# Gated dilated-attention and pooling layer with output projection and layer norm

A Trainium2 kernel in raw Bass, and a series of changes to it. Each change is traced through the code, then its result is given.

The kernel runs 161 weight chunks: three arrive with the input in pieces, and the sync engine streams the rest through the three slots of `w_raw`. The Scalar engine copies each chunk into `w_hi`, the Vector engine writes the remainder into `w_lo` (the last chunk goes to `last_hi` and `last_lo`), and PE multiplies both parts. `hi_split` and `lo_split` count two halves per chunk, and `chunk_done` tells the Scalar engine when a ring slot is free again. Eight head steps use 96 chunks, one chunk holds the pool map, the `B_STEPS` loop takes 48 for the gates and merge, and 16 form the output projection. At the end the Vector engine adds the residual and normalises blocks of `res`, which the sync engine stores as `out_ready` rises.

## The inputs

The reference program's inputs, by name, type and shape:

~~~text
x: float32 [1, 256, 2048]
w_in: float32 [1, 2048, 16384]
b_gate: float32 [1, 4096]
w_pool: float32 [1, 4, 256, 256]
pool_scale: float32 [1, 1024]
w_proj_attn: float32 [1, 1024, 2048]
w_proj_pool: float32 [1, 1024, 2048]
w_out: float32 [1, 2048, 2048]
ln_gamma: float32 [1, 2048]
ln_beta: float32 [1, 2048]
~~~

## The kernel

This version passes the check below. Parts that the changes do not touch are left out, as marked.

~~~python
from contextlib import ExitStack
import numpy as np
import concourse.bass as bass
from concourse import mybir
F32 = mybir.dt.float32
F32R = mybir.dt.float32r
ALU = mybir.AluOpType
ACT = mybir.ActivationFunctionType
P = 128
SEQ = 256
D_MODEL = 2048
HEADS = 8
HEAD_DIM = 128
DILATED = ((128, 1), (512, 4), (2048, 16))
GROUPS = len(DILATED)
POOL_WINDOWS = (2, 4, 8, 16)
POOL_GROUP = 256
POOL_WIDTH = D_MODEL // 2
POOL_TILES = POOL_WIDTH // P
POOL_STEPS = 4
POOL_COEFS = POOL_STEPS + 1
LN_EPS = 1e-5
ALPHA = 2.0 ** 0.25
SCALE = HEAD_DIM ** -0.5
NEG_INF = -1e30
TT = SEQ // P
KT = D_MODEL // P
OT = D_MODEL // P
HALF = KT // 2
CHUNK = KT * P
RING = 3
AHEAD = 2
WARM_UP = 8
KEEP_UP = 10
PIECES = tuple((k, k + 2) for k in range(0, KT, 2))
ABREAST = RING
SIDE_BY_SIDE = 6
BY_CHUNK = 3
APART = (ABREAST - 1, ABREAST)
PIECE_COLS = SEQ + ABREAST * P
A_STEPS = HEADS
B_STEPS, B_CHUNKS = 4, 12
QK, V_GROUP, V_CHUNKS, V_TILES = 2 * GROUPS, 4, 4, 6
A_BANKED = QK + 3
def groups_by(h):
    return -(-GROUPS * (h + 1) // V_GROUP)
def has_values(h):
    return groups_by(h) > groups_by(h - 1)
def a_chunks(h):
    return A_BANKED + V_CHUNKS * has_values(h)
def z_attn_at(h):
    return QK + V_CHUNKS if has_values(h) else QK + 2
def u_pool_at(h):
    return z_attn_at(h) + 1 if has_values(h) else QK
def z_pool_at(h):
    return u_pool_at(h) + 1
def turns_at(h):
    return z_attn_at(h) - 1
START = [sum(a_chunks(h) for h in range(before)) for before in range(A_STEPS + 1)]
POOL_MAP = START[A_STEPS]
BANKED = [A_BANKED * h + (j if j < QK else max(j - (a_chunks(h) - A_BANKED), QK))
          for h in range(A_STEPS) for j in range(a_chunks(h))]
def value_runs(group):
    first = group * V_GROUP % V_TILES
    fits = min(V_GROUP, V_TILES - first)
    runs = [(0, first, fits)] + ([(fits, 0, V_GROUP - fits)] if fits < V_GROUP else [])
    return [tuple(P * tile for tile in run) for run in runs]
B_FIRST = POOL_MAP + 1
C_FIRST = B_FIRST + B_STEPS * B_CHUNKS
CHUNKS = C_FIRST + OT
BLOCK = 512
ROWS = 5
BLOCKS = D_MODEL // BLOCK
BLOCK_CHUNKS = OT // BLOCKS
BLOCK_KT = KT // BLOCK_CHUNKS
FROM = 1
SCORES_AFTER, SOFTMAX_SUM = QK, QK + 1
VALUE_PARTS = [TT * sum(len(value_runs(g)) for g in range(before)) for before in range(groups_by(A_STEPS - 1) + 1)]
KEYS = SEQ + (GROUPS - 1) * P
PT_BANKS = 2
PAD = 16
LINE = 512
FIRST_TOGETHER, A_TOGETHER, B_TOGETHER = 2, 1, 1
assert all(dilation % TT == 0 for _, dilation in DILATED[1:])
TOKENS = np.arange(SEQ).reshape(P, TT).T.reshape(-1)
def banked(n, j):
    c = n + j
    return BANKED[c] if c < POOL_MAP else A_STEPS * A_BANKED + c - B_FIRST
def bank_of(n, j):
    c = n + j
    return BANKED[c] % 2 if c < POOL_MAP else c % 2
def banked_per(n):
    return B_CHUNKS
def layer_kernel(nc, first_d, x_d, stream_d, bias_d, scale_d, gamma_d, rows_d, row_kind_d, ident_d, mask_d,
                 coef_d, inv_d, beta_d, out_d):
    with ExitStack() as ctx:
        def sem(name):
            return ctx.enter_context(nc.semaphore(name))
        def psum(name, shape):
            return ctx.enter_context(nc.psum_tensor(name, shape, F32))
        arena = ctx.enter_context(nc.sbuf_tensor("arena", [P, 206 * 256], F32))
        del arena
        base = nc.sbuf_base - 206 * 1024
        base = (base + 31) // 32 * 32
        def place(at, items):
            made = []
            for name, shape, dt in items:
                made.append(nc.alloc_sbuf_tensor_at(name, [P] + shape, dt, offset=at))
                at += 4 * int(np.prod(shape))
            return at, made
        at, (xt, w_raw, w_hi, w_lo, ident, coef, gate_bias, half_bias, pool_scale,
             nmax, smax, den, rden, stats, mv, rstd, shift_parts, shift,
             row_kind) = place(base, [
                 ("xt", [KT, 2, SEQ], F32R),
                 ("w_raw", [RING, CHUNK], F32), ("w_hi", [RING, CHUNK], F32R),
                 ("w_lo", [RING, CHUNK], F32R), ("ident", [P], F32),
                 ("coef", [POOL_TILES * POOL_COEFS], F32), ("gate_bias", [2 * OT], F32),
                 ("half_bias", [2 * OT], F32), ("pool_scale", [POOL_TILES], F32),
                 ("nmax", [8], F32), ("smax", [8], F32), ("den", [8], F32), ("rden", [8], F32),
                 ("stats", [TT, 2 * BLOCKS, 6], F32), ("mv", [TT, 8], F32), ("rstd", [8], F32),
                 ("shift_parts", [TT, 8], F32), ("shift", [8], F32),
                 ("row_kind", [8], F32)])
        at_ya = at + (base - at) % LINE
        skew = LINE - (at_ya - at)
        at, (ya,) = place(at_ya, [("ya", [HEADS, 2, SEQ], F32R)])
        at_p = at
        at, (p_hi, p_lo) = place(at_p, [("p_hi", [POOL_TILES, SEQ], F32R),
                                        ("p_lo", [POOL_TILES, SEQ], F32R)])
        at_szp = at + skew
        at, (szp, corr, gate_f, th_gate, gate, mixed_f, sum_f) = place(at_szp, [
            ("szp", [POOL_TILES, SEQ], F32), ("corr", [2, SEQ], F32), ("gate_f", [2, SEQ], F32),
# ... lines 132 to 147 left out
        end_b, (yp, merged) = place(at_phase + (base - at_phase) % LINE, [
            ("yp", [POOL_TILES, 2, SEQ], F32R), ("merged", [OT, 2, SEQ], F32R)])
        _, (yp_f,) = place(end_b - 2 * 2 * SEQ * 4, [("yp_f", [2, 2 * SEQ], F32)])
        _, (res,) = place(at_p, [("res", [TT, D_MODEL], F32)])
        _, (gamma, rows) = place(at_ya, [("gamma", [D_MODEL], F32), ("rows", [D_MODEL], F32)])
        _, (rows_hi, rows_signed) = place(at_phase, [
            ("rows_hi", [D_MODEL], F32), ("rows_signed", [D_MODEL], F32)])
        _, (shift_rows, row_parts) = place(at_szp, [
            ("shift_rows", [TT, P], F32R), ("row_parts", [D_MODEL], F32R)])
        _, (last_hi, last_lo, beta, shifted) = place(base, [
            ("last_hi", [CHUNK], F32R), ("last_lo", [CHUNK], F32R), ("beta", [D_MODEL], F32),
            ("shifted", [2, BLOCK], F32)])
        _, (corr_pair, pair_f) = place(at_szp, [("corr_pair", [2, SEQ], F32), ("pair_f", [2, SEQ], F32)])
        assert max(end_a, end_b) <= nc.sbuf_usable_end, (end_a, end_b, nc.sbuf_usable_end)
        proj_ps = psum("proj_ps", [P, 2, 512])
        attn_ps = psum("attn_ps", [P, 4 * 512])
        value_ps = psum("value_ps", [P, 512])
        mixed_ps = psum("mixed_ps", [P, 512])
        v_ps = (attn_ps[:, 1536:1536 + V_GROUP * P], value_ps[:, 0:V_GROUP * P])
        proj_pair = attn_ps[:, 0:1024].rearrange("p (b c) -> p b c", b=2)
        def block_sum(c, t):
            return (value_ps, mixed_ps)[t] if c % 2 == 0 else attn_ps[:, (2 + t) * 512:(3 + t) * 512]
        HALF_BLOCK = BLOCK // 2
        def last_sum(h):
            return attn_ps[:, 3 * 512:3 * 512 + HALF_BLOCK] if h == 0 else mixed_ps[:, 0:HALF_BLOCK]
        def norm_shift(c):
            return attn_ps[:, c * 512:(c + 1) * 512] if c < 2 else proj_ps[:, c - 2, :]
        piece_landed = [sem(f"piece_landed{q}") for q in range(len(PIECES))]
        consts_landed = sem("consts_landed")
        tail_landed = sem("tail_landed")
        piece_hi_done = sem("piece_hi_done")
        piece_lo_done = sem("piece_lo_done")
        raw_landed = [sem(f"raw_landed{s}") for s in range(RING)]
        zeros_ready = sem("zeros_ready")
        x_hi_done = sem("x_hi_done")
        x_lo_done = sem("x_lo_done")
        hi_split = sem("hi_split")
        lo_split = sem("lo_split")
        chunk_done = sem("chunk_done")
        act_evac = sem("act_evac")
        tanh_done = sem("tanh_done")
        proj_free = sem("proj_free")
        bias_ready = sem("bias_ready")
        qk_split = sem("qk_split")
        scores_ready = sem("scores_ready")
        max_ready = sem("max_ready")
        exp_done = sem("exp_done")
        probs_ready = sem("probs_ready")
# ... lines 196 to 211 left out
        last_rows_done = sem("last_rows_done")
        rows_added = sem("rows_added")
        rows_split = sem("rows_split")
        row_turned = sem("row_turned")
        shift_rows_ready = sem("shift_rows_ready")
        norm_shift_ready = sem("norm_shift_ready")
        vec = sem("vec")
        var_ready = sem("var_ready")
        std_ready = sem("std_ready")
        shift_ready = sem("shift_ready")
        out_ready = sem("out_ready")
        out_landed = sem("out_landed")
        N_CONSTS = 6
        CONSTS = 16 * N_CONSTS
        block = ctx.enter_context(nc.Block())
        def piece_cols(q):
            return slice(PIECES[q][0] * P, PIECES[q][1] * P)
        def piece_raw(q):
            return first_raw[:, PIECES[q][0] * PIECE_COLS:PIECES[q][1] * PIECE_COLS]
        def piece_x(q):
            before, upto = PIECES[q]
            return piece_raw(q)[:, 0:(upto - before) * SEQ].rearrange("p (k s) -> p k s", s=SEQ)
        def piece_w(q):
            before, upto = PIECES[q]
            return piece_raw(q)[:, (upto - before) * SEQ:(upto - before) * PIECE_COLS].rearrange(
                "p (n c) -> p n c", n=ABREAST)
        def parts_of(q):
            return [slice(n, n + 1) for n in range(ABREAST)] if q < BY_CHUNK else [slice(0, ABREAST)]
        def x_parts_of(q):
            before, upto = PIECES[q]
            return [slice(k, k + 1) for k in range(before, upto)] if q == 0 else [slice(before, upto)]
        def x_parts_done(k):
            q = k // (PIECES[0][1] - PIECES[0][0])
            return k + 1 if q == 0 else PIECES[0][1] + q
        def parts_done(n, q):
            return q * ABREAST + n + 1 if q < BY_CHUNK else BY_CHUNK * (ABREAST - 1) + q + 1
        def apart(j):
            return attn_ps[:, (j - APART[0]) * 512:(j - APART[0] + 1) * 512]
        def landed(eng, n, j, i, per):
            eng.wait_ge(raw_landed[(n + j) % RING], 16 * ((n + j) // RING) + i * (16 * per // RING))
        @block.sync
        def _(sp):
            def load(slot, chunk):
                sp.dma_start(w_raw[:, slot, :], stream_d[chunk, :, :]).then_inc(raw_landed[slot], 16)
            for q, (before, upto) in enumerate(PIECES):
                lies = slice(P * before * PIECE_COLS, P * upto * PIECE_COLS)
                sp.dma_start(piece_raw(q), first_d[lies].rearrange("(p c) -> p c", p=P)).then_inc(piece_landed[q], 16)
            for slot in range(RING):
                load(slot, RING + slot)
            for dst, src in ((mask[:, :, :], mask_d), (ident[:, :], ident_d), (coef[:, :], coef_d),
                             (gate_bias[:, :], bias_d), (pool_scale[:, :], scale_d), (inv[:, :, :], inv_d)):
                sp.dma_start(dst, src).then_inc(consts_landed, 16)
            whole = (CHUNKS - RING) // RING
            with sp.Fori(1, whole) as i:
                for j in range(RING):
                    sp.wait_ge(lo_split, i * (2 * RING) + 2 * (j + 1))
                    sp.dma_start(w_raw[:, j, :],
                                 stream_d[bass.ds(i * RING + (RING + j), 1), :, :]
                                 .rearrange("a p n -> (a p) n")).then_inc(raw_landed[j], 16)
            for n in range(RING * (whole + 1), CHUNKS):
                sp.wait_ge(lo_split, 2 * (n - RING + 1))
                load(n % RING, n)
            for n in range(TT * BLOCKS):
                sp.wait_ge(out_ready, n + 1)
                t, cols = n // BLOCKS, slice(n % BLOCKS * BLOCK, (n % BLOCKS + 1) * BLOCK)
                sp.dma_start(out_d[t, :, cols], res[:, t, cols]).then_inc(out_landed, 16)
            sp.wait_ge(out_landed, 16 * TT * BLOCKS)
        @block.tensor
        def _(pe):
            mm, turn = nc.tensor.matmul, nc.tensor.transpose
            def product(out, a_hi, a_lo, b_hi, b_lo, first=True, last=True):
                mm(out, a_hi, b_hi, start=first, stop=False)
                mm(out, a_hi, b_lo, start=False, stop=False)
                return mm(out, a_lo, b_hi, start=False, stop=last)
            def k_tiles(slot, ks, moving, lo_count=None):
                for k in ks:
                    bank, tile, first, last = moving(k)
                    mm(bank, w_hi[:, slot, k * P:(k + 1) * P], tile.rearrange("p a s -> p (a s)"),
                       start=first, stop=False)
                if lo_count is not None:
                    pe.wait_ge(lo_split, lo_count)
                for k in ks:
                    bank, tile, first, last = moving(k)
                    done = mm(bank[:, SEQ:2 * SEQ], w_lo[:, slot, k * P:(k + 1) * P], tile[:, 0, :],
                              start=False, stop=last)
                return done
            def chunk(n, j, i, per, moving, together=A_TOGETHER, between=None):
                slot = (n + j) % RING
                for half in range(2):
                    count = 2 * (n + j) + half + 1 + i * (2 * per)
                    pe.wait_ge(hi_split if together > 1 else lo_split, count)
                    for k in range(half * HALF, (half + 1) * HALF, together):
                        lo_first = together > 1 and k == half * HALF
                        done = k_tiles(slot, range(k, k + together), moving, count if lo_first else None)
                    if half == 0 and between is not None:
                        between()
                done.then_inc(chunk_done, 1)
            def next_bank(n, j, i):
                pe.wait_ge(proj_free, FROM + banked(n, j) + i * banked_per(n))
            def from_x(bank):
                return lambda k: (proj_ps[:, bank, :], xt[:, k, :, :], k == 0, k == KT - 1)
            def first_bank(n):
                return apart(n) if n in APART else proj_ps[:, n, :]
            def first_part(n, q):
                bank, ks = first_bank(n), range(*PIECES[q])
                pe.wait_ge(piece_hi_done, parts_done(n, q))
                for k in ks:
                    pe.wait_ge(x_lo_done, x_parts_done(k))
                    mm(bank, w_hi[:, n, k * P:(k + 1) * P], xt[:, k, :, :].rearrange("p a s -> p (a s)"),
                       start=(k == 0), stop=False)
                pe.wait_ge(piece_lo_done, parts_done(n, q))
                for k in ks:
                    done = mm(bank[:, SEQ:2 * SEQ], w_lo[:, n, k * P:(k + 1) * P], xt[:, k, 0, :],
                              start=False, stop=(k == KT - 1))
                return done
            def first_chunks():
                for q in range(SIDE_BY_SIDE):
                    for n in range(ABREAST):
                        first_part(n, q)
                for n in range(ABREAST):
                    for q in range(SIDE_BY_SIDE, len(PIECES)):
                        done = first_part(n, q)
                    done.then_inc(chunk_done, 1)
# ... lines 335 to 441 left out
            def from_y(k):
                bank, kk = k // HALF, k % HALF
                return (attn_ps[:, bank * 512:(bank + 1) * 512], (ya, yp)[bank][:, kk, :, :],
                        kk == 0, kk == HALF - 1)
# ... lines 446 to 456 left out
            def out_weights(n, part):
                return (last_hi, last_lo)[part][:, :] if n == CHUNKS - 1 else (w_hi, w_lo)[part][:, n % RING, :]
            def out_products(n, kk, t):
                c, k = (n - C_FIRST) // BLOCK_CHUNKS, (n - C_FIRST) % BLOCK_CHUNKS * BLOCK_KT + kk
                cols, tokens = slice(kk * BLOCK, (kk + 1) * BLOCK), slice(t * P, (t + 1) * P)
                if k == 0 and c >= 2:
                    pe.wait_ge(rows_added, TT * (c - 2) + t + 1)
                return product(block_sum(c, t)[:, :], merged[:, k, 0, tokens], merged[:, k, 1, tokens],
                               out_weights(n, 0)[:, cols], out_weights(n, 1)[:, cols], k == 0, k == KT - 1)
            pe.wait_ge(merged_split, OT - 1)
            for n in range(C_FIRST, CHUNKS - BLOCK_CHUNKS):
                if n == C_FIRST + BLOCK_CHUNKS - 1:
                    pe.wait_ge(merged_split, OT)
                for kk in range(BLOCK_KT):
                    if kk % 2 == 0:
                        pe.wait_ge(lo_split, 2 * n + kk // 2 + 1)
                    for t in range(TT):
                        done = out_products(n, kk, t)
                done.then_inc(chunk_done, 1)
            for n in range(CHUNKS - BLOCK_CHUNKS, CHUNKS):
                for kk in range(BLOCK_KT):
                    if kk % 2 == 0:
                        pe.wait_ge(lo_split, 2 * n + kk // 2 + 1)
                    done = out_products(n, kk, 0)
            done.then_inc(first_rows_done, 1)
# ... lines 482 to 486 left out
                    done = product(last_sum(h), merged[:, k, 0, P:SEQ], merged[:, k, 1, P:SEQ],
                                   out_weights(n, 0)[:, cols], out_weights(n, 1)[:, cols], k == 0, k == KT - 1)
                done.then_inc(last_rows_done, 1)
            for _ in range(KEEP_UP):
                mm(value_ps[:, :], merged[:, 0, 0, P:SEQ], last_hi[:, 0:BLOCK], start=True, stop=True)
            pe.wait_ge(shift_ready, 1)
            turn(value_ps[0:ROWS, 0:P], shift_parts[:, 1, 0:ROWS], ident[:, :]).then_inc(row_turned, 1)
            pe.wait_ge(rows_split, 1)
            pe.wait_ge(shift_rows_ready, 1)
            for c in range(1, BLOCKS):
                mm(norm_shift(c)[:, :], shift_rows[0:ROWS, 1, :], row_parts[0:ROWS, c * BLOCK:(c + 1) * BLOCK],
                   start=True, stop=True).then_inc(norm_shift_ready, 1)
        @block.scalar
        def _(act):
            activation = nc.scalar.activation
            def hi_part(slot, half):
                cols = slice(half * HALF * P, (half + 1) * HALF * P)
                activation(w_hi[:, slot, cols], w_raw[:, slot, cols], ACT.Copy).then_inc(hi_split, 1)
            def split_hi(n, j, i, per):
                landed(act, n, j, i, per)
                if n or j >= RING or per:
                    act.wait_ge(chunk_done, FROM + n + j - AHEAD + i * per)
                for half in range(2):
                    hi_part((n + j) % RING, half)
            def correction(n, j, i, per, pair=False, own_bank=False):
                act.wait_ge(chunk_done, FROM + n + j + 1 + i * per)
                if pair:
                    act.wait_ge(proj_free, FROM + banked(n, j) - 2 + i * banked_per(n))
                    activation(corr_pair[:, :, :], proj_pair[:, :, SEQ:2 * SEQ], ACT.Copy).then_inc(act_evac, 1)
                else:
                    b = bank_of(n, j)
                    source = (apart(n + j) if own_bank else proj_ps[:, b, :])[:, SEQ:2 * SEQ]
                    activation(corr[:, b, :], source, ACT.Copy).then_inc(act_evac, 1)
                act.wait_ge(proj_free, FROM + banked(n, j) + i * banked_per(n))
            for q, (before, upto) in enumerate(PIECES):
                act.wait_ge(piece_landed[q], 16)
                for k in x_parts_of(q):
                    activation(xt[:, k, 0, :], piece_x(q)[:, k.start - before:k.stop - before, :],
                               ACT.Copy).then_inc(x_hi_done, 1)
                for n in parts_of(q):
                    activation(w_hi[:, n, piece_cols(q)], piece_w(q)[:, n, :], ACT.Copy).then_inc(piece_hi_done, 1)
            act.sem_inc(hi_split, 2 * ABREAST)
            def exp_probs(i):
                act.wait_ge(max_ready, i + 1)
                for t in range(TT):
                    activation(s_sb[:, t, :], s_sb[:, t, :], ACT.Exp, bias=nmax[:, t:t + 1], scale=SCALE,
                               accum_out=den[:, t:t + 1]).then_inc(exp_done, 1)
            def v_hi_parts(i):
                act.wait_ge(chunk_done, FROM + START[i] + z_attn_at(i))
                for t in range(TT):
                    for source, dst, width in value_runs(groups_by(i) - 1):
                        activation(v_hi[:, t, dst:dst + width], v_ps[t][:, source:source + width],
                                   ACT.Copy).then_inc(v_hi_done, 1)
            def pt_hi_parts(i):
                for b in range(PT_BANKS):
                    act.wait_ge(pt_ready, i * PT_BANKS + b + 1)
                    activation(pt[:, b, 0, :], attn_ps[:, b * 512:(b + 1) * 512],
                               ACT.Copy).then_inc(pt_hi_done, 1)
# ... lines 545 to 561 left out
            def mix_correction(i):
                act.wait_ge(mixed_ready, i + 1)
                activation(mixed_corr[:, :], mixed_ps[:, SEQ:2 * SEQ], ACT.Copy).then_inc(mixed_corr_done, 1)
            for i in range(A_STEPS - 1):
# ... lines 566 to 568 left out
            split_hi(POOL_MAP, AHEAD, 0, 0)
            act.wait_ge(chunk_done, FROM + POOL_MAP + 1)
            act.dma_start(res[:, :, :], x_d).then_inc(tail_landed, 16)
            mix_correction(A_STEPS - 1)
            for g in range(POOL_TILES // 2):
                act.wait_ge(yp_f_ready, g + 1)
                activation(yp[:, 2 * g:2 * g + 2, 0, :],
                           yp_f[:, g % 2, :].rearrange("p (m s) -> p m s", m=2), ACT.Copy).then_inc(yp_hi_done, 1)
            act.wait_ge(bias_ready, 1)
            with act.Fori(0, B_STEPS) as i:
                for j in range(B_CHUNKS):
                    split_hi(B_FIRST, j + AHEAD, i, B_CHUNKS)
                    correction(B_FIRST, j, i, B_CHUNKS, pair=j % 3 == 2)
                    if j % 3 < 2:
                        act.wait_ge(proj_free, FROM + banked(B_FIRST, j) + 1 + i * B_CHUNKS)
                        activation(th_gate[:, j % 3, :], gate_f[:, j % 3, :], ACT.Tanh,
                                   bias=half_bias[:, bass.ds(i * 4 + ((j % 3) * OT + j // 3), 1)],
                                   scale=0.5).then_inc(tanh_done, 1)
            act.wait_ge(chunk_done, FROM + C_FIRST)
            act.dma_start(gamma[:, :], gamma_d).then_inc(tail_landed, 16)
            act.dma_start(beta[:, :], beta_d).then_inc(tail_landed, 16)
            act.dma_start(rows[0:ROWS, :], rows_d).then_inc(tail_landed, 16)
            act.dma_start(row_kind[0:ROWS, 0:2], row_kind_d).then_inc(tail_landed, 16)
            whole = (OT - AHEAD) // RING
            with act.Fori(0, whole) as i:
                for j in range(RING):
                    split_hi(C_FIRST, j + AHEAD, i, RING)
            for e in range(whole * RING + AHEAD, OT - 1):
                split_hi(C_FIRST, e, 0, 0)
            landed(act, CHUNKS - 1, 0, 0, 0)
            for half in range(2):
                cols = slice(half * HALF * P, (half + 1) * HALF * P)
                activation(last_hi[:, cols], w_raw[:, (CHUNKS - 1) % RING, cols], ACT.Copy).then_inc(hi_split, 1)
            activation(rstd[:, 4:5], ident[:, 0:1], ACT.Sqrt)
            for t in range(TT):
                act.wait_ge(var_ready, t + 1)
                activation(rstd[:, t:t + 1], mv[:, t, 2:3], ACT.Sqrt).then_inc(std_ready, 1)
            act.wait_ge(row_turned, 1)
            activation(shift_rows[0:ROWS, 1, :], value_ps[0:ROWS, 0:P], ACT.Copy).then_inc(shift_rows_ready, 1)
        @block.vector
        def _(dve):
            tt, ts = nc.vector.tensor_tensor, nc.vector.tensor_scalar
            stt, copy = nc.vector.scalar_tensor_tensor, nc.vector.tensor_copy
            class Chain:
                count, per, i = 0, 0, 0
                def ready(self):
                    dve.wait_ge(vec, self.count + (self.i * self.per if self.per else 0))
                def add(self, ins):
                    ins.then_inc(vec, 1)
                    self.count += 1
                def link(self, ins):
                    self.add(ins)
                    self.ready()
            chain = Chain()
            for counted in (proj_free, pt_split, v_split, mixed_free):
                dve.sem_inc(counted, FROM)
            def lo_part(slot, half):
                cols = slice(half * HALF * P, (half + 1) * HALF * P)
                tt(w_lo[:, slot, cols], w_raw[:, slot, cols], w_hi[:, slot, cols].bitcast(F32),
                   ALU.subtract).then_inc(lo_split, 1)
            def split_lo(n, j, i, per):
                slot = (n + j) % RING
                for half in range(2):
                    dve.wait_ge(hi_split, 2 * (n + j) + half + 1 + i * (2 * per))
                    lo_part(slot, half)
            def halves_summed(dst, n, j, i, own_bank=False):
                dve.wait_ge(act_evac, banked(n, j) + 1 + i * banked_per(n))
                source = (apart(n + j) if own_bank else proj_ps[:, bank_of(n, j), :])[:, 0:SEQ]
                tt(dst, source, corr[:, bank_of(n, j), :], ALU.add).then_inc(proj_free, 1)
            def freed(n, j, i):
                dve.wait_ge(proj_free, FROM + banked(n, j) + 1 + i * banked_per(n))
            nc.vector.memset(zeros[:, :].bitcast(F32), 0.0).then_inc(zeros_ready, 1)
            for q, (before, upto) in enumerate(PIECES):
                for k in x_parts_of(q):
                    dve.wait_ge(x_hi_done, x_parts_done(k.stop - 1))
                    tt(xt[:, k, 1, :], piece_x(q)[:, k.start - before:k.stop - before, :],
                       xt[:, k, 0, :].bitcast(F32), ALU.subtract).then_inc(x_lo_done, 1)
                for n in parts_of(q):
                    dve.wait_ge(piece_hi_done, parts_done(n.stop - 1, q))
                    tt(w_lo[:, n, piece_cols(q)], piece_w(q)[:, n, :],
                       w_hi[:, n, piece_cols(q)].bitcast(F32), ALU.subtract).then_inc(piece_lo_done, 1)
            dve.sem_inc(lo_split, 2 * ABREAST)
            for pad in (u_pad, pool_a, pool_b):
                chain.add(nc.vector.memset(pad[:, 0:PAD], 0.0))
            chain.ready()
            def sigmoid(z, count, i, per):
                dve.wait_ge(tanh_done, count + i * per)
                chain.link(ts(gate[:, z, :], th_gate[:, z, :], 0.5, 0.5, ALU.mult, ALU.add))
            def masked_max(i):
# ... lines 658 to 675 left out
            def normalise(i):
                dve.wait_ge(exp_done, i * 2 + 2)
                chain.link(nc.vector.reciprocal(rden[:, 0:2], den[:, 0:2]))
                for t in range(TT):
                    ts(s_sb[:, t, :], s_sb[:, t, :], rden[:, t:t + 1], None, ALU.mult).then_inc(probs_ready, 1)
# ... lines 681 to 696 left out
            def in_halves(row):
                return row.rearrange("p (n a) -> p a n", a=TT)
            def tile_of(t, tile):
                return t[:, bass.ds(tile, 1), :].rearrange("p a s -> p (a s)")
            def split(src, parts, tile, signal):
                both = parts[:, bass.ds(tile, 1), :, :].rearrange("p a b s -> p (a b) s")
                chain.link(copy(both[:, 0, :], src))
                tt(both[:, 1, :], src, both[:, 0, :].bitcast(F32), ALU.subtract).then_inc(signal, 1)
            def pt_lo_parts(i):
                for b in range(PT_BANKS):
                    dve.wait_ge(pt_hi_done, i * PT_BANKS + b + 1)
                    tt(pt[:, b, 1, :], attn_ps[:, b * 512:(b + 1) * 512],
                       pt[:, b, 0, :].bitcast(F32), ALU.subtract).then_inc(pt_split, 1)
            def v_lo_parts(i):
                group = groups_by(i) - 1
                runs = value_runs(group)
                for t in range(TT):
                    dve.wait_ge(v_hi_done, VALUE_PARTS[group] + (t + 1) * len(runs))
                    for source, dst, width in runs:
                        tt(v_lo[:, t, dst:dst + width], v_ps[t][:, source:source + width],
                           v_hi[:, t, dst:dst + width].bitcast(F32), ALU.subtract).then_inc(v_split, 1)
            def head(i, first):
                z_attn, u_pool, z_pool = z_attn_at(i), u_pool_at(i), z_pool_at(i)
                for j in range(a_chunks(i)):
# ... lines 721 to 746 left out
                    if j == u_pool:
                        dve.wait_ge(act_evac, banked(n, 0) + 1)
                        main, rest = (row.rearrange("p (a n) -> p a n", a=TT)
                                      for row in (proj_ps[:, bank_of(n, 0), 0:SEQ], corr[:, bank_of(n, 0), :]))
                        tt(in_halves(u_pad[:, PAD:PAD + SEQ]), main, rest, ALU.add).then_inc(proj_free, 1)
                    if j == z_pool:
                        halves_summed(gate_f[:, 1, :], n, 0, 0)
# ... lines 754 to 757 left out
            def gated_mix(i):
                dve.wait_ge(mixed_corr_done, i + 1)
                tt(mixed_f[:, :], mixed_ps[:, 0:SEQ], mixed_corr[:, :], ALU.add).then_inc(mixed_free, 1)
                dve.wait_ge(mixed_free, FROM + i + 1)
                chain.link(tt(mixed_f[:, :], mixed_f[:, :], silu_za[:, :], ALU.mult))
                split(mixed_f[:, :], ya, i, y_split)
# ... lines 764 to 767 left out
            split_lo(POOL_MAP, AHEAD, 0, 0)
            ts(half_bias[:, :], gate_bias[:, :], 0.5, None, ALU.mult).then_inc(bias_ready, 1)
            gated_mix(A_STEPS - 1)
            chain.per = 0
            for g in range(POOL_TILES // 2):
# ... lines 773 to 778 left out
                tt(yp_f[:, g % 2, :], attn_ps[:, g * 512:(g + 1) * 512],
                   szp[:, 2 * g:2 * g + 2, :].rearrange("p a s -> p (a s)"), ALU.mult).then_inc(yp_f_ready, 1)
                if g % 2 == 1:
                    for b in (g - 1, g):
                        dve.wait_ge(yp_hi_done, b + 1)
                        tt(yp[:, 2 * b:2 * b + 2, 1, :], yp_f[:, b % 2, :].rearrange("p (m s) -> p m s", m=2),
                           yp[:, 2 * b:2 * b + 2, 0, :].bitcast(F32), ALU.subtract).then_inc(yp_split, 1)
            per_b = 4 * 5
            start_b = chain.count
            with dve.Fori(0, B_STEPS) as i:
                chain.i, chain.per = i, per_b
                for j in range(B_CHUNKS):
                    split_lo(B_FIRST, j + AHEAD, i, B_CHUNKS)
                    tanhs = 2 * A_STEPS + j // 3 * 2
                    if j % 3 < 2:
                        if j % 3 == 1:
                            sigmoid(0, tanhs + 1, i, 2 * B_STEPS)
                        halves_summed(gate_f[:, j % 3, :], B_FIRST, j, i)
                    else:
                        sigmoid(1, tanhs + 2, i, 2 * B_STEPS)
                        dve.wait_ge(act_evac, banked(B_FIRST, j) + 1 + i * B_CHUNKS)
                        tt(pair_f[:, :, :], proj_pair[:, :, 0:SEQ], corr_pair[:, :, :],
                           ALU.add).then_inc(proj_free, 1)
# ... lines 802 to 806 left out
            chain.count, chain.per = start_b + per_b * B_STEPS, 0
            def add_rows(c, t):
                at = res[:, t, c * BLOCK:(c + 1) * BLOCK]
                stt(out=at, in0=at, scalar=ALPHA, in1=block_sum(c, t)[:, :],
                    op0=ALU.mult, op1=ALU.add).then_inc(rows_added, 1)
            def statistics(c, t):
                dve.wait_ge(rows_added, TT * c + t + 1)
                chain.add(nc.vector.bn_stats(stats[:, t, c, :], res[:, t, c * BLOCK:(c + 1) * BLOCK]))
            def times_gamma(c, t):
                at = res[:, t, c * BLOCK:(c + 1) * BLOCK]
                chain.add(tt(at, at, gamma[:, c * BLOCK:(c + 1) * BLOCK], ALU.mult))
            def last_half(h):
                cols = slice((BLOCKS - 1) * BLOCK + h * HALF_BLOCK, (BLOCKS - 1) * BLOCK + (h + 1) * HALF_BLOCK)
                at = res[:, 1, cols]
                dve.wait_ge(last_rows_done, h + 1)
                stt(out=at, in0=at, scalar=ALPHA, in1=last_sum(h), op0=ALU.mult, op1=ALU.add).then_inc(rows_added, 1)
                dve.wait_ge(rows_added, TT * (BLOCKS - 1) + 1 + h + 1)
                chain.add(nc.vector.bn_stats(stats[:, 1, BLOCKS - 1 + h, :], at))
                if h == 1:
                    variance(1)
                chain.ready()
                chain.add(tt(at, at, gamma[:, cols], ALU.mult))
            def variance(t):
                chain.ready()
                chain.link(nc.vector.bn_aggr(mv[:, t, 0:2], stats[:, t, 0:BLOCKS + t, :].rearrange("p a s -> p (a s)")))
                ts(mv[:, t, 2:3], mv[:, t, 1:2], LN_EPS, None, ALU.add).then_inc(var_ready, 1)
            def token_rstd(t):
                dve.wait_ge(std_ready, t + 1)
                chain.add(nc.vector.reciprocal(rstd[:, 2 + t:3 + t], rstd[:, t:t + 1]))
            def token_shift(t, parts):
                chain.ready()
                for out in (shift[:, t:t + 1], shift_parts[:, t, 0:1].bitcast(F32R),
                            shift_parts[:, t, 1:2].bitcast(F32R))[0:3 if parts else 1]:
                    chain.add(stt(out=out, in0=mv[:, t, 0:1], scalar=-1.0, in1=rstd[:, 2 + t:3 + t],
                                  op0=ALU.mult, op1=ALU.mult))
                chain.ready()
            def normalise_here(t, c):
                cols = slice(c * BLOCK, (c + 1) * BLOCK)
                at = res[:, t, cols]
                chain.link(stt(out=shifted[:, c % 2, :], in0=gamma[:, cols], scalar=shift[:, t:t + 1],
                               in1=beta[:, cols], op0=ALU.mult, op1=ALU.add))
                stt(out=at, in0=at, scalar=rstd[:, 2 + t:3 + t], in1=shifted[:, c % 2, :],
                    op0=ALU.mult, op1=ALU.add).then_inc(out_ready, 1)
            def normalise_rows(t, c):
                dve.wait_ge(norm_shift_ready, c)
                at = res[:, t, c * BLOCK:(c + 1) * BLOCK]
                stt(out=at, in0=at, scalar=rstd[:, 2 + t:3 + t], in1=norm_shift(c)[:, :],
                    op0=ALU.mult, op1=ALU.add).then_inc(out_ready, 1)
            def split_rows():
                chain.link(copy(rows_hi[0:ROWS, :].bitcast(F32R), rows[0:ROWS, :]))
                chain.link(ts(rows_signed[0:ROWS, :], rows_hi[0:ROWS, :], row_kind[0:ROWS, 1:2], None, ALU.mult))
                stt(out=row_parts[0:ROWS, :], in0=rows[0:ROWS, :], scalar=row_kind[0:ROWS, 0:1],
                    in1=rows_signed[0:ROWS, :], op0=ALU.mult, op1=ALU.add).then_inc(rows_split, 1)
            chain.link(nc.vector.memset(shift_parts[:, :, :], 1.0))
            for e in range(OT - 1):
                if e + AHEAD < OT - 1:
                    split_lo(C_FIRST, e + AHEAD, 0, 0)
                if e + AHEAD == OT - 1:
                    for half in range(2):
                        cols = slice(half * HALF * P, (half + 1) * HALF * P)
                        dve.wait_ge(hi_split, 2 * (CHUNKS - 1) + half + 1)
                        tt(last_lo[:, cols], w_raw[:, (CHUNKS - 1) % RING, cols], last_hi[:, cols].bitcast(F32),
                           ALU.subtract).then_inc(lo_split, 1)
                if e % BLOCK_CHUNKS == BLOCK_CHUNKS - 1:
                    c = e // BLOCK_CHUNKS
                    dve.wait_ge(chunk_done, FROM + C_FIRST + e + 1)
                    dve.wait_ge(tail_landed, 16 * 5)
                    for t in range(TT):
                        add_rows(c, t)
# ... lines 876 to 889 left out
            token_shift(0, False)
            for b in range(BLOCKS):
                normalise_here(0, b)
            last_half(0)
            last_half(1)
            token_rstd(1)
            token_shift(1, True)
            tt(shift_parts[:, 1, 2:3].bitcast(F32R), shift[:, 1:2], shift_parts[:, 1, 0:1],
               ALU.subtract).then_inc(shift_ready, 1)
            normalise_here(1, 0)
            for b in range(1, BLOCKS):
                normalise_rows(1, b)
def _mask():
    t, s = TOKENS[:, None], TOKENS[None, :]
    rows = []
    for tile in range(TT):
        own = slice(tile * P, (tile + 1) * P)
        parts = []
        for g, (window, dilation) in enumerate(DILATED):
            sees = (s <= t) & (t - s <= window) & ((t - s) % dilation == 0)
            m = np.where(sees, 0.0, NEG_INF).astype(np.float32)
            parts.append(m[own] if g == 0 else m[own, own])
        rows.append(np.concatenate(parts, axis=1))
    return np.ascontiguousarray(np.stack(rows, axis=1))
def _pool_tables():
    coef = np.zeros((POOL_TILES, POOL_COEFS), np.float32)
    inv = np.zeros((POOL_TILES, PAD), np.float32)
    for tile in range(POOL_TILES):
        w = POOL_WINDOWS[tile * P // POOL_GROUP]
        coef[tile, :int(np.log2(w))] = 1.0
        coef[tile, POOL_STEPS] = 1.0 / w
        inv[tile] = 1.0 / np.minimum(np.arange(1, PAD + 1), w).astype(np.float32)
    return (np.ascontiguousarray(np.broadcast_to(coef.reshape(1, -1), (P, POOL_TILES * POOL_COEFS))),
            np.ascontiguousarray(np.broadcast_to(inv.reshape(1, POOL_TILES, PAD), (P, POOL_TILES, PAD))))
def _tiles(w):
    k, n = w.shape
    return w.reshape(k // P, P, n // P, P).transpose(2, 1, 0, 3)
# ... lines 927 to 957 left out
def _first(xt, stream):
    parts = [xt.transpose(1, 0, 2)] + [stream[n].reshape(P, KT, P) for n in range(ABREAST)]
    return np.concatenate([np.concatenate([part[:, before:upto].reshape(P, -1) for part in parts], axis=1).reshape(-1)
                           for before, upto in PIECES])
def kernel(x, w_in, b_gate, w_pool, pool_scale, w_proj_attn, w_proj_pool, w_out, ln_gamma, ln_beta):
# ... lines 963 to 987 left out
    args = [nc.dram_tensor(k, v.shape, mybir.dt.from_np(v.dtype), kind="ExternalInput").ap()
            for k, v in arrays.items()]
    args.append(nc.dram_tensor("out_rows", (TT, P, D_MODEL), F32, kind="ExternalOutput").ap())
# ... lines 991 to 996 left out
~~~

## The check

Each version is built for the chip and then run in the instruction-level simulator with its race detector on. The run must end, and the outputs must be finite and agree with the reference within bounds. A version can fail by a data race (a PSUM bank conflict among them), a semaphore race, a deadlock, NaN or inf, wrong values, a read of memory that it has not written, or a refusal by the build. The simulator fills memory that was never written with NaN and refuses most reads of bytes that still belong to an earlier tile.

## Change 1, to the kernel above

~~~diff
--- before.py
+++ after.py
@@ -30,6 +30,7 @@
 CHUNK = KT * P
 RING = 3
 AHEAD = 2
+POOLED = 0
 WARM_UP = 8
 KEEP_UP = 10
 PIECES = tuple((k, k + 2) for k in range(0, KT, 2))
@@ -605,6 +606,20 @@
                 activation(rstd[:, t:t + 1], mv[:, t, 2:3], ACT.Sqrt).then_inc(std_ready, 1)
             act.wait_ge(row_turned, 1)
             activation(shift_rows[0:ROWS, 1, :], value_ps[0:ROWS, 0:P], ACT.Copy).then_inc(shift_rows_ready, 1)
+        @block.gpsimd
+        def _(pool):
+            with pool.Fori(0, B_STEPS) as i:
+                for j in range(AHEAD, B_CHUNKS + AHEAD):
+                    n = B_FIRST + j
+                    if n % RING != POOLED:
+                        continue
+                    pool.wait_ge(lo_split, 2 * n + i * (2 * B_CHUNKS))
+                    for half in range(2):
+                        cols = slice(half * HALF * P, (half + 1) * HALF * P)
+                        pool.wait_ge(hi_split, 2 * n + half + 1 + i * (2 * B_CHUNKS))
+                        nc.gpsimd.tensor_tensor(w_lo[:, POOLED, cols], w_raw[:, POOLED, cols],
+                                                w_hi[:, POOLED, cols].bitcast(F32),
+                                                ALU.subtract).then_inc(lo_split, 1)
         @block.vector
         def _(dve):
             tt, ts = nc.vector.tensor_tensor, nc.vector.tensor_scalar
@@ -631,6 +646,12 @@
                 for half in range(2):
                     dve.wait_ge(hi_split, 2 * (n + j) + half + 1 + i * (2 * per))
                     lo_part(slot, half)
+            def split_lo_shared(n, j, i, per):
+                if (n + j) % RING == POOLED:
+                    return
+                if (n + j - 1) % RING == POOLED:
+                    dve.wait_ge(lo_split, 2 * (n + j) + i * (2 * per))
+                split_lo(n, j, i, per)
             def halves_summed(dst, n, j, i, own_bank=False):
                 dve.wait_ge(act_evac, banked(n, j) + 1 + i * banked_per(n))
                 source = (apart(n + j) if own_bank else proj_ps[:, bank_of(n, j), :])[:, 0:SEQ]
@@ -788,7 +809,7 @@
             with dve.Fori(0, B_STEPS) as i:
                 chain.i, chain.per = i, per_b
                 for j in range(B_CHUNKS):
-                    split_lo(B_FIRST, j + AHEAD, i, B_CHUNKS)
+                    split_lo_shared(B_FIRST, j + AHEAD, i, B_CHUNKS)
                     tanhs = 2 * A_STEPS + j // 3 * 2
                     if j % 3 < 2:
                         if j % 3 == 1:
~~~

In the `B_STEPS` loop, the GpSimd engine now computes the `w_lo` halves of chunks whose ring slot is `POOLED` = 0, and `split_lo_shared` makes the Vector engine skip those chunks and wait on `lo_split` around them. Two things are to be checked: whether `lo_split` counts halves in chunk order at the loop's edges, and whether PE has finished reading each `w_lo` slot before the GpSimd engine overwrites it.

`lo_split` stands at 2c once chunks 0 to c - 1 are split. The pooled chunks are 99, 102, 105 and 108, plus 12 per trip. GpSimd first waits for `2 * n + i * (2 * B_CHUNKS)`: 198 at entry, supplied by `split_lo(POOL_MAP, AHEAD, 0, 0)` for chunk 98, and 222 at chunk 111, after the Vector engine's chunk 110. After each pooled chunk the Vector engine waits, for 200 before chunk 100. The last pooled chunk is 144; chunk 145, still in the loop, waits for 290, and 146 and 147 are both the Vector engine's. One engine at a time may add, so the counts follow chunk order at both edges.

`correction` for chunk c awaits `chunk_done` at `FROM` + c + 1, so the `FROM` + c - 2 in `split_hi` means that chunk c - 3 is done. That increment rides on the chunk's last matmul, and the Trainium skill (TensorE: Matmul & The Clock Gate) states that matmuls complete in program order. GpSimd waits for the resulting `hi_split` before each half, so PE has finished with slot 0.

Verdict: it passes the check.

Result: the version passed the check.

## Change 2, to the kernel above

This one passes the check and is taken as given; a later change starts from it.

~~~diff
--- before.py
+++ after.py
@@ -154,9 +154,9 @@
             ("rows_hi", [D_MODEL], F32), ("rows_signed", [D_MODEL], F32)])
         _, (shift_rows, row_parts) = place(at_szp, [
             ("shift_rows", [TT, P], F32R), ("row_parts", [D_MODEL], F32R)])
-        _, (last_hi, last_lo, beta, shifted) = place(base, [
+        _, (last_hi, last_lo, beta, shifted, pool_shifted) = place(base, [
             ("last_hi", [CHUNK], F32R), ("last_lo", [CHUNK], F32R), ("beta", [D_MODEL], F32),
-            ("shifted", [2, BLOCK], F32)])
+            ("shifted", [2, BLOCK], F32), ("pool_shifted", [BLOCK], F32)])
         _, (corr_pair, pair_f) = place(at_szp, [("corr_pair", [2, SEQ], F32), ("pair_f", [2, SEQ], F32)])
         assert max(end_a, end_b) <= nc.sbuf_usable_end, (end_a, end_b, nc.sbuf_usable_end)
         proj_ps = psum("proj_ps", [P, 2, 512])
~~~

## Change 3, on top of change 2

~~~diff
--- before.py
+++ after.py
@@ -70,6 +70,7 @@
 CHUNKS = C_FIRST + OT
 BLOCK = 512
 ROWS = 5
+POOL_BLOCK = 1
 BLOCKS = D_MODEL // BLOCK
 BLOCK_CHUNKS = OT // BLOCKS
 BLOCK_KT = KT // BLOCK_CHUNKS
@@ -110,7 +111,7 @@
             return at, made
         at, (xt, w_raw, w_hi, w_lo, ident, coef, gate_bias, half_bias, pool_scale,
              nmax, smax, den, rden, stats, mv, rstd, shift_parts, shift,
-             row_kind) = place(base, [
+             row_kind, eps) = place(base, [
                  ("xt", [KT, 2, SEQ], F32R),
                  ("w_raw", [RING, CHUNK], F32), ("w_hi", [RING, CHUNK], F32R),
                  ("w_lo", [RING, CHUNK], F32R), ("ident", [P], F32),
@@ -119,7 +120,7 @@
                  ("nmax", [8], F32), ("smax", [8], F32), ("den", [8], F32), ("rden", [8], F32),
                  ("stats", [TT, 2 * BLOCKS, 6], F32), ("mv", [TT, 8], F32), ("rstd", [8], F32),
                  ("shift_parts", [TT, 8], F32), ("shift", [8], F32),
-                 ("row_kind", [8], F32)])
+                 ("row_kind", [8], F32), ("eps", [8], F32)])
         at_ya = at + (base - at) % LINE
         skew = LINE - (at_ya - at)
         at, (ya,) = place(at_ya, [("ya", [HEADS, 2, SEQ], F32R)])
@@ -218,9 +219,14 @@
         vec = sem("vec")
         var_ready = sem("var_ready")
         std_ready = sem("std_ready")
+        eps_ready = sem("eps_ready")
         shift_ready = sem("shift_ready")
         out_ready = sem("out_ready")
         out_landed = sem("out_landed")
+        pool_shift_ready = sem("pool_shift_ready")
+        pool_out_ready = sem("pool_out_ready")
+        pool_scaled = sem("pool_scaled")
+        centred_ready = sem("centred_ready")
         N_CONSTS = 6
         CONSTS = 16 * N_CONSTS
         block = ctx.enter_context(nc.Block())
@@ -271,10 +277,20 @@
             for n in range(RING * (whole + 1), CHUNKS):
                 sp.wait_ge(lo_split, 2 * (n - RING + 1))
                 load(n % RING, n)
-            for n in range(TT * BLOCKS):
-                sp.wait_ge(out_ready, n + 1)
-                t, cols = n // BLOCKS, slice(n % BLOCKS * BLOCK, (n % BLOCKS + 1) * BLOCK)
+            def store(t, b):
+                cols = slice(b * BLOCK, (b + 1) * BLOCK)
                 sp.dma_start(out_d[t, :, cols], res[:, t, cols]).then_inc(out_landed, 16)
+            for b in range(BLOCKS):
+                sp.wait_ge(out_ready, b + 1)
+                store(0, b)
+            sp.wait_ge(out_ready, BLOCKS + 1)
+            store(1, 0)
+            sp.wait_ge(out_ready, BLOCKS + 2)
+            store(1, 2)
+            sp.wait_ge(pool_out_ready, 1)
+            store(1, POOL_BLOCK)
+            sp.wait_ge(out_ready, BLOCKS + 3)
+            store(1, 3)
             sp.wait_ge(out_landed, 16 * TT * BLOCKS)
         @block.tensor
         def _(pe):
@@ -813,6 +829,8 @@
                 dve.wait_ge(rows_added, TT * c + t + 1)
                 chain.add(nc.vector.bn_stats(stats[:, t, c, :], res[:, t, c * BLOCK:(c + 1) * BLOCK]))
             def times_gamma(c, t):
+                if (c, t) == (POOL_BLOCK, 1):
+                    return
                 at = res[:, t, c * BLOCK:(c + 1) * BLOCK]
                 chain.add(tt(at, at, gamma[:, c * BLOCK:(c + 1) * BLOCK], ALU.mult))
             def last_half(h):
@@ -828,8 +846,8 @@
                 chain.add(tt(at, at, gamma[:, cols], ALU.mult))
             def variance(t):
                 chain.ready()
-                chain.link(nc.vector.bn_aggr(mv[:, t, 0:2], stats[:, t, 0:BLOCKS + t, :].rearrange("p a s -> p (a s)")))
-                ts(mv[:, t, 2:3], mv[:, t, 1:2], LN_EPS, None, ALU.add).then_inc(var_ready, 1)
+                nc.vector.bn_aggr(mv[:, t, 0:2],
+                                  stats[:, t, 0:BLOCKS + t, :].rearrange("p a s -> p (a s)")).then_inc(var_ready, 1)
             def token_rstd(t):
                 dve.wait_ge(std_ready, t + 1)
                 chain.add(nc.vector.reciprocal(rstd[:, 2 + t:3 + t], rstd[:, t:t + 1]))
@@ -848,7 +866,7 @@
                 stt(out=at, in0=at, scalar=rstd[:, 2 + t:3 + t], in1=shifted[:, c % 2, :],
                     op0=ALU.mult, op1=ALU.add).then_inc(out_ready, 1)
             def normalise_rows(t, c):
-                dve.wait_ge(norm_shift_ready, c)
+                dve.wait_ge(norm_shift_ready, c - POOL_BLOCK)
                 at = res[:, t, c * BLOCK:(c + 1) * BLOCK]
                 stt(out=at, in0=at, scalar=rstd[:, 2 + t:3 + t], in1=norm_shift(c)[:, :],
                     op0=ALU.mult, op1=ALU.add).then_inc(out_ready, 1)
@@ -857,6 +875,7 @@
                 chain.link(ts(rows_signed[0:ROWS, :], rows_hi[0:ROWS, :], row_kind[0:ROWS, 1:2], None, ALU.mult))
                 stt(out=row_parts[0:ROWS, :], in0=rows[0:ROWS, :], scalar=row_kind[0:ROWS, 0:1],
                     in1=rows_signed[0:ROWS, :], op0=ALU.mult, op1=ALU.add).then_inc(rows_split, 1)
+            nc.vector.memset(eps[:, :], LN_EPS).then_inc(eps_ready, 1)
             chain.link(nc.vector.memset(shift_parts[:, :, :], 1.0))
             for e in range(OT - 1):
                 if e + AHEAD < OT - 1:
@@ -896,8 +915,9 @@
             token_shift(1, True)
             tt(shift_parts[:, 1, 2:3].bitcast(F32R), shift[:, 1:2], shift_parts[:, 1, 0:1],
                ALU.subtract).then_inc(shift_ready, 1)
+            dve.sem_inc(pool_shift_ready, 1)
             normalise_here(1, 0)
-            for b in range(1, BLOCKS):
+            for b in range(POOL_BLOCK + 1, BLOCKS):
                 normalise_rows(1, b)
 def _mask():
     t, s = TOKENS[:, None], TOKENS[None, :]
~~~

The change adds the buffer `eps`, the semaphore `eps_ready` and four other semaphores, reorders the output stores around `pool_out_ready`, removes the `LN_EPS` addition from `variance`, and takes block `POOL_BLOCK` of token tile 1 from the Vector engine. Two things are to be checked: whether the `mv` column that the `ACT.Sqrt` activations read is written beforehand, and whether `pool_out_ready` reaches the value that `sp` waits for.

`variance` now writes `mv[:, t, 0:2]` with `bn_aggr`, which itself raises `var_ready`; the `ts` that wrote `mv[:, t, 2:3]` is gone. The Scalar stream is unchanged: after `act.wait_ge(var_ready, t + 1)` it runs `activation(rstd[:, t:t + 1], mv[:, t, 2:3], ACT.Sqrt)`. `mv` has its own bytes in the first `place` list, and no printed line now writes its column 2. The wait passes and the activation reads memory that holds nothing. `eps` is filled by a memset, but no activation takes it as bias.

`sp` waits for `pool_out_ready` 1 before `store(1, POOL_BLOCK)`, and no printed line raises that semaphore, so this is a second fault. It is met later: `sp` reaches that wait after `out_ready` 6, and `out_ready` begins with `normalise_here(0, b)`, which uses `rstd[:, 2:3]`, the reciprocal of token tile 0's `ACT.Sqrt` result.

The row scales of both token tiles are computed from that column.

Verdict: it reads memory that it has not written, or goes out of bounds.

Result: the version read memory that it had not written, or went out of bounds.

~~~text
RuntimeError: Attempt to read data for sbuf tensor mv_63 (id: 21) accessed memory that's uninitialized
~~~

## Change 4, on top of change 1

~~~diff
--- before.py
+++ after.py
@@ -184,6 +184,7 @@
         x_lo_done = sem("x_lo_done")
         hi_split = sem("hi_split")
         lo_split = sem("lo_split")
+        pool_lo_done = sem("pool_lo_done")
         chunk_done = sem("chunk_done")
         act_evac = sem("act_evac")
         tanh_done = sem("tanh_done")
@@ -613,13 +614,12 @@
                     n = B_FIRST + j
                     if n % RING != POOLED:
                         continue
-                    pool.wait_ge(lo_split, 2 * n + i * (2 * B_CHUNKS))
                     for half in range(2):
                         cols = slice(half * HALF * P, (half + 1) * HALF * P)
                         pool.wait_ge(hi_split, 2 * n + half + 1 + i * (2 * B_CHUNKS))
                         nc.gpsimd.tensor_tensor(w_lo[:, POOLED, cols], w_raw[:, POOLED, cols],
                                                 w_hi[:, POOLED, cols].bitcast(F32),
-                                                ALU.subtract).then_inc(lo_split, 1)
+                                                ALU.subtract).then_inc(pool_lo_done, 1)
         @block.vector
         def _(dve):
             tt, ts = nc.vector.tensor_tensor, nc.vector.tensor_scalar
@@ -650,7 +650,8 @@
                 if (n + j) % RING == POOLED:
                     return
                 if (n + j - 1) % RING == POOLED:
-                    dve.wait_ge(lo_split, 2 * (n + j) + i * (2 * per))
+                    dve.wait_ge(pool_lo_done, 2 * ((j - 1 - AHEAD) // RING + 1) + i * (2 * per // RING))
+                    dve.sem_inc(lo_split, 2)
                 split_lo(n, j, i, per)
             def halves_summed(dst, n, j, i, own_bank=False):
                 dve.wait_ge(act_evac, banked(n, j) + 1 + i * banked_per(n))
~~~

The GpSimd engine now signals its `w_lo` halves on a new semaphore, `pool_lo_done`, and drops its `lo_split` wait, while `split_lo_shared` waits on `pool_lo_done` and adds 2 to `lo_split` by `dve.sem_inc`. Two things are to be checked: whether the `pool_lo_done` threshold matches the halves finished in every iteration, and whether that `sem_inc` is ordered after the Vector engine's earlier `lo_split` increments.

`split_lo_shared` is called with j from 2 to 13. Pooled chunks, where 97 + j divides by 3, are j = 2, 5, 8, 11, so GpSimd adds 8 to `pool_lo_done` per trip. The wait falls at j = 3, 6, 9, 12, where `2 * ((j - 1 - AHEAD) // RING + 1)` gives 2, 4, 6, 8, and `i * (2 * per // RING)` adds 8 per trip. Each threshold is the count after the preceding chunk's second half; the last is 32, for chunk 144. GpSimd's `hi_split` wait still follows PE's release of the slot.

`dve.sem_inc(lo_split, 2)` runs on the sequencer. The Trainium skill (PSUM — Partial Sum Buffer) says that such instructions do not wait for earlier engine work, and that the Vector queue is strict FIFO. The increments before it belong to the slot-2 chunk. That split is followed by `sigmoid(1, tanhs + 2, i, 2 * B_STEPS)`, whose `chain.link` waits for a later Vector instruction; for chunk 98 the `chain.link` in `gated_mix(A_STEPS - 1)` does so. `lo_split` thus reads 198 before it becomes 200, with GpSimd's halves already written.

Verdict: it passes the check.

Result: the version passed the check.

## Change 5, to the kernel above

~~~diff
--- before.py
+++ after.py
@@ -30,6 +30,7 @@
 CHUNK = KT * P
 RING = 3
 AHEAD = 2
+POOLED = 2
 WARM_UP = 8
 KEEP_UP = 10
 PIECES = tuple((k, k + 2) for k in range(0, KT, 2))
@@ -631,6 +632,12 @@
                 for half in range(2):
                     dve.wait_ge(hi_split, 2 * (n + j) + half + 1 + i * (2 * per))
                     lo_part(slot, half)
+            def split_lo_shared(n, j, i, per):
+                if (n + j) % RING == POOLED:
+                    return
+                if (n + j - 1) % RING == POOLED:
+                    dve.wait_ge(lo_split, 2 * (n + j) + i * (2 * per))
+                split_lo(n, j, i, per)
             def halves_summed(dst, n, j, i, own_bank=False):
                 dve.wait_ge(act_evac, banked(n, j) + 1 + i * banked_per(n))
                 source = (apart(n + j) if own_bank else proj_ps[:, bank_of(n, j), :])[:, 0:SEQ]
@@ -788,7 +795,7 @@
             with dve.Fori(0, B_STEPS) as i:
                 chain.i, chain.per = i, per_b
                 for j in range(B_CHUNKS):
-                    split_lo(B_FIRST, j + AHEAD, i, B_CHUNKS)
+                    split_lo_shared(B_FIRST, j + AHEAD, i, B_CHUNKS)
                     tanhs = 2 * A_STEPS + j // 3 * 2
                     if j % 3 < 2:
                         if j % 3 == 1:
~~~

The change adds `POOLED` = 2 and `split_lo_shared`, which the Vector engine's `B_STEPS` loop now calls, returning early for chunks in slot `POOLED` and waiting on `lo_split` before the chunk that follows each. Two things are to be checked: whether the `w_lo` halves of the chunks in slot `POOLED` are written before PE reads them, and whether `lo_split` can reach the count that `split_lo_shared` waits for.

In the `B_STEPS` loop the Vector engine's call with `j + AHEAD` covers chunks 99 to 110 in the first trip. Slot 2 holds 101, 104, 107 and 110. For these `split_lo_shared` returns before `split_lo`, and no other printed line writes `w_lo` for them. PE would read that slot only after its `lo_split` wait in `chunk`, so chunk 101 needs 203 first.

Chunk 98 is split before the loop, which leaves `lo_split` at 198. Chunk 99 waits for `2 * (n + j)` = 198, which is met, and raises the count to 200; chunk 100 raises it to 202. Chunk 101 is skipped. Chunk 102 follows a slot-2 chunk, so the Vector engine waits for 204 while the count is 202.

Only the Vector engine raises `lo_split`, and it is stopped in that wait. PE stands at chunk 101 waiting for 203. `sp` needs 204 to load chunk 104. The Scalar engine waits for the `proj_free` of chunk 100, which `halves_summed` would raise behind the stopped wait. The missing two counts never come.

Verdict: it deadlocks.

Result: the version deadlocked.

~~~text
DeadlockException: Deadlock detected!
simulate(): machine quiescent with 37 timeline(s) still parked — deadlock:
  core 0 I-4028: parked on DeviceAcquire { device: Engine { engine: PE, component: WAIT_STAGE }, role: OTHER, parts: DeviceParts { mask: 65535, mode: 0 } }
  core 0 I-4028: parked on SemWait { wait: SyncWait { sync_type: semaphore, id: 119, ant_name: Some("lo_split"), wait_mode: sem_ge_reg, wait_value: None, wait_reg: Some("PE_tmp_4025") }, receive_overhead_ns: 29 }
  core 0 I-4029: parked on DeviceAcquire { device: Engine { engine: PE, component: WAIT_STAGE }, role: OTHER, parts: DeviceParts { mask: 65535, mode: 0 } }
  core 0 I-4030: parked on DeviceAcquire { device: Engine { engine: PE, component: WAIT_STAGE }, role: OTHER, parts: DeviceParts { mask: 65535, mode: 0 } }
[cut]
~~~
